# A change to a kernel

A Trainium2 kernel in raw Bass. Each change is traced through the code before it is run; then its result is given, and at the end why.

## The inputs

From the reference program:

~~~python
D_MODEL = 1024
BATCH = 1
SEQ = 2048
DEPTH = 2
DEC_BATCH = 8
DEC_SEQ = 4
PAST_LEN = 2048
PAGE_SIZE = 128
A_HEADS = 8
A_KV_HEADS = 2
A_GROUP = A_HEADS // A_KV_HEADS
A_HEAD_DIM = 64
WINDOW = 128
A_ROT_DIM = A_HEAD_DIM // 4
ROPE_THETA_A = 500000.0
B_HEADS = 4
B_DK = 128
B_DV = 128
RET_CHUNK = 128
ROPE_THETA_B = 10000.0
EPS = 1e-6
A_WIDTH = A_HEADS * A_HEAD_DIM
A_KV_WIDTH = A_KV_HEADS * A_HEAD_DIM
B_QK_WIDTH = B_HEADS * B_DK
B_V_WIDTH = B_HEADS * B_DV
MIX_WIDTH = A_WIDTH + B_V_WIDTH
SPLITS = (A_WIDTH, A_KV_WIDTH, A_KV_WIDTH, A_WIDTH, B_QK_WIDTH, B_QK_WIDTH, B_V_WIDTH, B_V_WIDTH)
IN_WIDTH = A_WIDTH + 2 * A_KV_WIDTH + A_WIDTH + 2 * B_QK_WIDTH + 2 * B_V_WIDTH
kernel_name = 'hymba_swa_sink_retention_step'
_drawn_inputs = setup_inputs
def setup_inputs(seed: int = 0) -> dict:
    key = jax.random.key(seed)
    ks = jax.random.split(key, 11)
    w_buf = min(WINDOW, PAST_LEN)
    f32 = jnp.float32
    return {
        'x_prompt': jax.random.normal(ks[0], (BATCH, SEQ, D_MODEL), f32),
        'x_sample': jax.random.normal(ks[1], (DEC_BATCH, DEC_SEQ, D_MODEL), f32),
        'cache_swa_k': jax.random.normal(ks[2], (DEPTH, DEC_BATCH, w_buf, A_KV_HEADS, A_HEAD_DIM), f32),
        'cache_swa_v': jax.random.normal(ks[3], (DEPTH, DEC_BATCH, w_buf, A_KV_HEADS, A_HEAD_DIM), f32),
        'state_ret': 0.5 * jax.random.normal(ks[4], (DEPTH, DEC_BATCH, B_HEADS, B_DK, B_DV), f32),
        'w_in': jax.random.normal(ks[5], (DEPTH, D_MODEL, IN_WIDTH), f32) * (D_MODEL ** -0.5),
        'w_out': jax.random.normal(ks[6], (DEPTH, MIX_WIDTH, D_MODEL), f32) * (MIX_WIDTH ** -0.5),
        'norm_g': 1.0 + 0.02 * jax.random.normal(ks[7], (DEPTH, D_MODEL), f32),
        'q_norm_g': 1.0 + 0.02 * jax.random.normal(ks[8], (DEPTH, A_HEAD_DIM), f32),
        'k_norm_g': 1.0 + 0.02 * jax.random.normal(ks[9], (DEPTH, A_HEAD_DIM), f32),
        'sinks': 0.5 * jax.random.normal(ks[10], (DEPTH, A_HEADS), f32),
    }
def setup_inputs(seed=0):
    import zlib
    import numpy as np
    out = dict(_drawn_inputs(seed))
    spreads = {}
    factors = {'q_norm_g': 8.0, 'sinks': 47.389}
    for name, (base, spread) in spreads.items():
        noise = np.random.default_rng([zlib.crc32(name.encode()), seed]).standard_normal(out[name].shape)
        drawn = base * np.exp(spread * noise) if base else spread * noise
        out[name] = jnp.asarray(drawn.astype(out[name].dtype))
    for name, factor in factors.items():
        out[name] = (out[name] * factor).astype(out[name].dtype)
    return out
~~~

## The kernel

This version passes the check below. Parts that the changes do not touch are left out, as marked.

~~~python
import concourse.bass as bass
from concourse import mybir
from contextlib import ExitStack
F32 = mybir.dt.float32
F16 = mybir.dt.float16
BF16 = mybir.dt.bfloat16
I32 = mybir.dt.int32
U16 = mybir.dt.uint16
ALU = mybir.AluOpType
ACT = mybir.ActivationFunctionType
AX = mybir.AxisListType
D_MODEL, SEQ, DEPTH, DEC_BATCH, DEC_SEQ, PAST = 1024, 2048, 2, 8, 4, 2048
# ... lines 13 to 20 left out
STEPS = TILES + 1
# ... lines 22 to 101 left out
class Step:
    def __init__(self, c, i=0):
        self.v, self.half, self.par = c + 2 * i, c // 2 + i, c % 2
        self.fixed = isinstance(i, int)
        self.sample = self.fixed and c == 0
        self.first = self.fixed and c == 1
# ... lines 108 to 128 left out
def trunk(nc, x_prompt, x_sample, cache_k, cache_v, state_ret, w_in, w_out, norm_g, q_g, k_g, sinks,
          rope_ap, rope_as, rope_bp, rope_bs, mask_a, mask_s, decay, decay_s, cols, ident,
          y_p, y_s, nk_p, nv_p, nst_p, nk_s, nv_s, nst_s, mixed):
    with ExitStack() as ctx:
# ... lines 133 to 140 left out
        land = sb("land", [P, 2, 2 * A_W + 2 * KV_W])
# ... lines 142 to 209 left out
        pe_piece, act_piece, dve_piece = sem("pe_piece"), sem("act_piece"), sem("dve_piece")
# ... lines 211 to 216 left out
        a_pt, a_po, a_pv, a_mx = sem("a_probsT"), sem("a_probsT_out"), sem("a_pv"), sem("a_mixed")
# ... lines 218 to 253 left out
        def m_banks(s):
            return XX if s.fixed and s.c < 2 else (TK, S0)
# ... lines 256 to 280 left out
        def hcols(s):
            return slice(s.col, s.col + s.rows) if s.fixed else bass.ds(s.col, P)
# ... lines 283 to 310 left out
        def _(pe):
# ... lines 312 to 331 left out
            def a_T(L, s):
                if s.sample:
                    pe.wait_ge(a_qk, an(L, s) + 1)
                    alone(pe, ckv_ld, (L + 1) * 32)
                    for g in range(A_KV):
                        for h in range(A_GROUP):
                            q, o = g * A_GROUP + h, (h * A_KV + g) * A_DIM
                            nc.tensor.transpose(TK[0:A_DIM, q * NS:(q + 1) * NS],
                                                land[0:NS, 0, o:o + A_DIM], eye[0:NS, 0:NS])
                        o = A_W + g * A_DIM
                        nc.tensor.transpose(TK[0:A_DIM, (A_HEADS + g) * NS:(A_HEADS + g + 1) * NS],
                                            land[0:NS, 0, o:o + A_DIM], eye[0:NS, 0:NS])
                    last = cached_keys(0)
                else:
                    if s.first:
                        pe.wait_ge(a_po, 2 * an(L, s))
                    pe.wait_ge(qk_lo, tn(L, s) + 1)
                    for i in range(A_HEADS):
                        nc.tensor.transpose(TK[:, :].bitcast(F16)[:, i * P:(i + 1) * P],
                                            q16[:, i, :, :].rearrange("p e d -> p (e d)"), eye16[:, :])
                    if not s.first:
                        pe.wait_ge(a_sm, 2 * an(L, s))
                    S16 = S0[:, :].bitcast(F16)
                    for g in range(A_KV):
                        nc.tensor.transpose(S16[:, g * P:(g + 1) * P], k16[:, g * P:(g + 1) * P], eye16[:, :])
                    for g in range(A_KV):
                        o = A_KV * P + g * A_DIM
                        last = nc.tensor.transpose(S16[0:A_DIM, (2 + g) * P:(3 + g) * P],
                                                   k16[:, o:o + A_DIM], eye16[:, :])
                last.then_inc(a_tk, 1)
# ... lines 362 to 366 left out
            def a_S(L, s, g):
                n = an(L, s)
                pe.wait_ge(a_te, n + 1)
                if not (s.sample and g == 0):
                    pe.wait_ge(a_sm, 2 * n + g)
                if s.sample:
                    if g == 1:
                        pe.wait_ge(a_po, 2 * n + 1)
                    lhs = qT[0:A_DIM, g * P:(g + 1) * P]
                    for q in range(2):
                        nc.tensor.matmul(SS[q][:, :], lhs, kts[0:A_DIM, q * 512:(q + 1) * 512],
                                         start=True, stop=True)
                    last = nc.tensor.matmul(TK[:, 0:NS], lhs, knew[0:A_DIM, g, :], start=True, stop=True)
                else:
                    for h in range(A_GROUP):
                        out = SS[h // 2][:, (h % 2) * 256:(h % 2) * 256 + 256]
                        q = (h * A_KV + g) * P
                        nc.tensor.matmul(out, qT16[:, q:q + P], kT_hi[:, g, :, :].rearrange("p b t -> p (b t)"),
                                         start=True, stop=False)
                        last = nc.tensor.matmul(out, qT16[0:A_DIM, q:q + P],
                                                kT_lo[:, g, :, :].rearrange("p b t -> p (b t)"),
                                                start=False, stop=True)
                last.then_inc(a_s, 1)
            def a_PT(L, s, g):
                if s.sample and g == 0:
                    pe.wait_ge(s_ce, L + 1)
                pe.wait_ge(a_ex, 2 * an(L, s) + g + 1)
                for q in range(8):
                    last = nc.tensor.transpose(XX[q // 4][:, (q % 4) * P:(q % 4 + 1) * P],
                                               prob[:, q * P:(q + 1) * P], eye[:, :])
                if s.sample:
                    last = nc.tensor.transpose(TK[0:NS, P:2 * P], prob[:, KEYS:KEYS + NS], eye[:, :])
                last.then_inc(a_pt, 1)
            def a_PV(L, s, g):
                n = an(L, s)
                if s.sample:
                    pe.wait_ge(a_po, 2 * n + g + 1)
                else:
                    pe.wait_ge(a_pl, 2 * tn(L, s) + g + 1)
                if not (s.sample and g == 0):
                    pe.wait_ge(a_mx, 2 * n + g)
                if s.sample:
                    for q in range(DEC_BATCH):
                        nc.tensor.matmul(OB[:, 0:A_DIM], pT[:, q * P:(q + 1) * P],
                                         cv[:, q, g * A_DIM:(g + 1) * A_DIM], start=(q == 0), stop=False)
                    o = A_W + KV_W + g * A_DIM
                    last = nc.tensor.matmul(OB[:, 0:A_DIM], pT[0:NS, KEYS:KEYS + P],
                                            land[0:NS, 0, o:o + A_DIM], start=False, stop=True)
                else:
                    for h in range(A_GROUP):
                        for q in range(2):
                            o = (h * 2 + q) * P
                            for e, ve in ((0, 0), (0, 1), (1, 0)):
                                last = nc.tensor.matmul(OB[:, h * A_DIM:(h + 1) * A_DIM], pT16[:, e, o:o + P],
                                                        v16[:, q, ve, g * A_DIM:(g + 1) * A_DIM],
                                                        start=(q == 0 and e == ve), stop=(q == 1 and e == 1))
                last.then_inc(a_pv, 1)
# ... lines 424 to 439 left out
            def b_OS(ph, L, s):
                n, b, r, st = bn(ph, L, s), lpar(ph, s), s.rows, state[hb(ph)]
                pe.wait_ge(b_dm, n + 1)
                pe.wait_ge(act_piece, apiece(ph, L, s, 1) + 1)
                if not s.sample:
                    pe.wait_ge(b_su, n)
                    pe.wait_ge(b_mx, n)
                else:
                    pe.wait_ge(sts_ld, (L * 2 + hb(ph) + 1) * 32)
                    if hb(ph) == 1:
                        pe.wait_ge(b_mx, n)
                    alone(pe, b_vb, L * 2 + hb(ph) + 1)
                for h in range(2):
                    v = land[0:r, b, 512 + h * P:512 + (h + 1) * P]
                    nc.tensor.matmul(OB[0:r, h * P:(h + 1) * P], stm[0:r, h * r:(h + 1) * r], v,
                                     start=True, stop=False)
                    if s.sample:
                        for q in range(DEC_BATCH):
                            last = nc.tensor.matmul(OB[0:r, h * P:(h + 1) * P], qtm[:, h, q * NS:(q + 1) * NS],
                                                    stS[:, h, q, :], start=False, stop=(q == DEC_BATCH - 1))
                    else:
                        last = nc.tensor.matmul(OB[0:r, h * P:(h + 1) * P], qkT[:, h * P:(h + 1) * P],
                                                st[:, h * P:(h + 1) * P], start=False, stop=True)
                for h in range(2):
                    k = land[0:r, b, (2 + h) * P:(3 + h) * P]
                    if s.sample:
                        for q, bk in enumerate(((S1, X0), (X1, S0))[h]):
                            last = nc.tensor.matmul(bk[:, :], k, vbd[0:r, h, 4 * q:4 * q + 4, :],
                                                    start=True, stop=True)
                    else:
                        last = nc.tensor.matmul(S1[:, h * P:(h + 1) * P], k, vd[:, b, h * P:(h + 1) * P],
                                                start=True, stop=True)
                last.then_inc(b_o, 1)
            def tr8(src, banks, r):
                for k in range(KT):
                    last = nc.tensor.transpose(banks[k // 4][:, (k % 4) * P:(k % 4) * P + r],
                                               src[0:r, k * P:(k + 1) * P], eye[0:r, 0:r])
                return last
            def o_Tm(L, s):
                alone(pe, o_ms, L * STEPS + s.v + 1)
                tr8(msc, m_banks(s), s.rows).then_inc(o_tm, 1)
            def h_T(L, s):
                n = hn(L, s)
                if not pro(L):
                    pe.wait_ge(h_lo, n)
                elif not (s.fixed and s.c < 2):
                    pe.wait_ge(h_lo, s.v - 1)
                alone(pe, h_xn, n + 1)
                tr8(xn_of(L, s), h_banks(L, s), s.rows).then_inc(h_t, 1)
            def step2(ph, L, s, f):
                for p in range(2):
                    for half in range(2):
                        proj(ph, L, s, p, half * KT // 2, (half + 1) * KT // 2)
                        for work in f[2 * p + half]:
                            work()
            def a_step(L, s, f):
                q = KT // 4
                proj("A", L, s, 0, 0, 2 * q)
                f[0]()
                proj("A", L, s, 0, 2 * q, 3 * q)
                f[1]()
                proj("A", L, s, 0, 3 * q, KT)
                f[2]()
                proj("A", L, s, 1, 0, KT)
                f[3]()
                proj("A", L, s, 2, 0, 3 * q)
# ... lines 506 to 522 stand in the diff
                    a_PT(L, s - 1, 0)
                    a_S(L, s - 1, 1)
                return [f0, f1, f2, f3, f4]
            def b_work(ph, L, s):
                return [[lambda: b_T(ph, L, s - 1)], [lambda: b_ST(ph, L, s - 1)],
                        [lambda: b_OS(ph, L, s - 1)], []]
            pe.wait_ge(id_ld, ID_LOADS * 16)
            for c in range(2):
                h_T(-1, Step(c))
            with pe.Fori(0, (STEPS - 3) // 2) as i:
                h_T(-1, Step(2, i))
                h_T(-1, Step(3, i))
            h_T(-1, Step(STEPS - 1))
            def layer(L, last):
                E = Step(STEPS - 1)
                pe.wait_ge(h_lo, (L + 1) * STEPS)
                pe.wait_ge(w_rd, wn(L, "A") + 1)
                nop = [lambda: None] * 5
                a_step(L, Step(0), nop)
                a_step(L, Step(1), a_work(L, Step(1), False))
                a_step(L, Step(2), a_work(L, Step(2)))
                with pe.Fori(0, (STEPS - 3) // 2) as i:
                    for c in (3, 4):
# ... lines 546 to 552 stand in the diff
                step2("B0", L, Step(1), [
                    [lambda: a_PV(L, E, 0), lambda: b_T("B0", L, Step(0))],
                    [lambda: a_PT(L, E, 1), lambda: b_ST("B0", L, Step(0))],
                    [lambda: a_PV(L, E, 1)],
                    [lambda: b_OS("B0", L, Step(0))]])
                for ph, lo in (("B0", 2), ("B1", 1)):
                    if ph == "B1":
                        pe.wait_ge(w_rd, wn(L, "B1") + 1)
                        step2("B1", L, Step(0), b_work("B0", L, E + 1))
                    for c in range(lo, 3):
                        step2(ph, L, Step(c), b_work(ph, L, Step(c)))
                    with pe.Fori(0, (STEPS - 3) // 2 - hb(ph)) as i:
                        for c in (3, 4):
                            step2(ph, L, Step(c, i), b_work(ph, L, Step(c, i)))
                step2("B1", L, E - 1, b_work("B1", L, E - 1))
                step2("B1", L, E, b_work("B1", L, E)[:3] + [[lambda: b_T("B1", L, E), lambda: o_Tm(L, Step(0))]])
                pe.wait_ge(w_rd, wn(L, "O") + 1)
                step2("O", L, Step(0), [
                    [lambda: b_ST("B1", L, E), lambda: o_Tm(L, Step(1))],
                    [lambda: b_OS("B1", L, E)], [], []])
                def o_work(s):
                    return [[] if s.fixed and s.c == STEPS - 1 else [lambda: o_Tm(L, s + 1)], [],
                            [] if last else [lambda: h_T(L, s - 1)], []]
                for c in (1, 2):
                    step2("O", L, Step(c), o_work(Step(c)))
                with pe.Fori(0, (STEPS - 5) // 2) as i:
                    for c in (3, 4):
                        step2("O", L, Step(c, i), o_work(Step(c, i)))
                step2("O", L, E - 1, o_work(E - 1))
                step2("O", L, E, o_work(E))
                if not last:
                    h_T(L, E)
            with pe.Fori(0, DEPTH - 1) as L:
                layer(L, False)
            layer(DEPTH - 1, True)
        @block.vector
        def _(v):
            V = nc.vector
            def rsqrt(ch, x, y, t):
                ch(V.tensor_scalar(y.bitcast(I32), x.bitcast(I32), 1, None, ALU.logical_shift_right))
                V.tensor_scalar(x, x, -0.5, None, ALU.mult)
                ch(V.tensor_scalar(y.bitcast(I32), y.bitcast(I32), -1.0, MAGIC, ALU.mult, ALU.add))
                for _ in range(NEWTON):
                    ch(V.tensor_tensor(t, y, y, ALU.mult))
                    ch(V.tensor_tensor(t, t, x, ALU.mult))
                    ch(V.scalar_tensor_tensor(out=y, in0=t, scalar=1.5, in1=y, op0=ALU.add, op1=ALU.mult))
            def bc(col, n):
                return col.broadcast_to([col.shape[0], n])
            def w_absmax(L, kind, half):
                v.wait_ge(w_ld[half], 64 * (wn(L, kind) + 3 + 2 * L))
                for k in range(4 * half, 4 * half + 4):
                    last = V.tensor_reduce(w_mx[:, k:k + 1], raw(kind, k), AX.X, ALU.max,
                                           apply_absolute_value=True)
                if half == 1:
                    ch = Chain(v, ch_wm, 2, wn(L, kind))
                    ch(last)
                    ch(V.tensor_tensor(w_mx[:, :], w_mx[:, :], ones[:, :] if kind == "O" else g_cur[:, :],
                                       ALU.mult))
                    V.tensor_reduce(w_m1[:, :], w_mx[:, :], AX.X, ALU.max,
                                    apply_absolute_value=True).then_inc(w_max, 1)
                    ch.end()
            def w_scale(L, kind):
                ch = Chain(v, ch_ws, 4, wn(L, kind))
                v.wait_ge(w_all, wn(L, kind) + 1)
                ch(V.tensor_scalar(w_q[:, :], w_am[:, :], TOP, TINY, ALU.mult, ALU.max))
                ch(V.reciprocal(w_s[:, :], w_q[:, :]))
                V.tensor_scalar(w_gs[:, :], ones[:, :] if kind == "O" else g_cur[:, :], w_s[:, 0:1], None,
# ... lines 620 to 661 left out
            def a_rotate(L, s, ch):
# ... lines 663 to 665 left out
                tab = t_ras[0:r, :, :] if s.sample else (
                    t_rap[:, s.tile, :, :] if s.fixed else
# ... lines 668 to 706 left out
            def a_plo(L, s, g):
                if s.sample:
                    return
                v.wait_ge(a_po, 2 * an(L, s) + g + 1)
                for q in range(2):
                    c = slice(q * 512, (q + 1) * 512)
                    last = V.scalar_tensor_tensor(out=pT16[:, 1, c], in0=XX[q][:, :], scalar=P_TOP,
                                                  in1=pT16[:, 0, c], op0=ALU.mult, op1=ALU.subtract)
                last.then_inc(a_pl, 1)
# ... lines 716 to 743 left out
            def a_mix(L, s, g):
# ... lines 745 to 752 left out
                v.wait_ge(a_pv, n + 1)
# ... lines 754 to 775 left out
            def b_rope(ph, L, s):
                r, b = s.rows, lpar(ph, s)
                v.wait_ge(pe_piece, piece(ph, L, s, 0) + 1)
                tab = t_rbs[0:r, :, :] if s.sample else (
                    t_rbp[:, s.tile, :, :] if s.fixed else
# ... lines 781 to 885 left out
                ch(V.tensor_scalar(xms[0:r, 0:1], xss[0:r, 0:1], 1.0 / D_MODEL, EPS, ALU.mult, ALU.add))
                y = xy[0:r, b:b + 1]
                rsqrt(ch, xms[0:r, 0:1], y, xt[0:r, 0:1])
                V.tensor_scalar(y, y, H_SCALE, None, ALU.mult).then_inc(h_rs, 1)
                ch.end()
            def h_rstd_pair(j):
                r, cols = (NS, slice(0, 1)) if j == 0 else (P, slice(0, 2))
                ch = Chain(v, ch_p, 1 + RSQRT_LINKS, j)
                v.wait_ge(h_sq, 2 * j + 1)
                ch(V.tensor_scalar(xms[0:r, cols], xss[0:r, cols], 1.0 / D_MODEL, EPS, ALU.mult, ALU.add))
                y = xy[0:r, 2 * (j % 2) + cols.start:2 * (j % 2) + cols.stop]
                rsqrt(ch, xms[0:r, cols], y, xt[0:r, cols])
                V.tensor_scalar(y, y, H_SCALE, None, ALU.mult).then_inc(h_rs, 1 if j == 0 else 2)
                ch.end()
            def w_convert(kind, k, n0):
                ch = Chain(v, ch_wd, 3 * len(CH[kind]), n0)
                for c, (_, n) in enumerate(CH[kind]):
                    t = w_tmp2[:, 0:n]
                    ch(V.tensor_scalar(t, raw(kind, k, c), w_gs[:, k:k + 1], None, ALU.mult))
                    ch(V.tensor_copy(w16(kind, k, c, 0), t))
                    ch(V.tensor_tensor(w16(kind, k, c, 1), t, w16(kind, k, c, 0), ALU.subtract))
                ch.end()
            E = Step(STEPS - 1)
            v.sem_inc(dve_piece, 1)
            V.memset(ones[:, :], 1.0)
            V.memset(r2[:, :], 0.0).then_inc(init, 1)
            v.wait_ge(init, 1)
            v.wait_ge(id_ld, ID_LOADS * 16)
            V.tensor_copy(eye16[:, :], eye[:, :])
            V.memset(kT_hi[:, :, :, :], 0.0)
            V.memset(kT_lo[:, :, :, :], 0.0)
            w_gain(0).then_inc(ch_l, 1)
            v.wait_ge(ch_l, 1)
            PAIRS = TILES // 2
            h_rstd_pair(0)
            h_rstd_pair(1)
            for j in range(1, PAIRS + 1):
                if j < PAIRS:
                    h_rstd_pair(j + 1)
                if j == 3:
                    w_scale(0, "A")
                h_lo_part(-1, Step(2 * j - 2))
                h_lo_part(-1, Step(2 * j - 1))
                if j in (1, 2):
                    w_absmax(0, "A", j - 1)
                if j > PAIRS - DVE_KT:
                    w_convert("A", KT - PAIRS + j - 1, j - 1 - PAIRS + DVE_KT)
            h_lo_part(-1, E)
            v.wait_ge(c_ld, CONST_LOADS * 16)
            def layer(L, last):
                V.tensor_copy(qk_g[:, :, :], qk_all[:, bass.ds(L, 1), :, :].rearrange("p o c d -> p (o c) d"))
                V.tensor_copy(sk[:, :], sk_all[:, bass.ds(L, 1), :].rearrange("p o k -> p (o k)"))
                V.tensor_scalar(nsk[:, :], sk_all[:, bass.ds(L, 1), :].rearrange("p o k -> p (o k)"), -1.0,
                                None, ALU.mult)
                V.tensor_copy(sks[:, :], sks_all[:, bass.ds(L, 1), :].rearrange("p o k -> p (o k)"))
                V.tensor_scalar(nsks[:, :], sks_all[:, bass.ds(L, 1), :].rearrange("p o k -> p (o k)"), -1.0,
                                None, ALU.mult).then_inc(ch_l, 1)
                v.wait_ge(ch_l, L * 2 + 2)
                ch = Chain(v, ch_g, 6, L)
                ch(V.tensor_reduce(g_mx[:, :], qk_g[:, :, :], AX.X, ALU.max, apply_absolute_value=True))
                ch(V.tensor_scalar(g_mx[:, :], g_mx[:, :], GAIN_MIN, None, ALU.max))
                ch(V.reciprocal(qk_s[:, :], g_mx[:, :]))
                ch(V.tensor_scalar(qk_s[:, :], qk_s[:, :], QK_TOP, None, ALU.mult))
                ch(V.tensor_scalar(unqk[:, 0:1], g_mx[:, 0:1], g_mx[:, 1:2], A_DIM ** -0.5 / QK_TOP ** 2,
                                   ALU.mult, ALU.mult))
                ch(V.tensor_scalar(unqk[:, 1:2], unqk[:, 0:1], -1.0, None, ALU.mult))
# ... lines 952 to 957 stand in the diff
                        a_mix(L, s - 2, 1)
                    if not s.sample:
                        a_vcopy(L, s - 1)
# ... lines 961 to 974 stand in the diff
                        w_absmax(L, "B0", c - 2)
                    if c == 4:
                        w_scale(L, "B0")
                with v.Fori(0, 6) as i:
# ... lines 979 to 984 stand in the diff
                V.memset(r1[:, 2048:2048 + 2 * 288], 0.0)
                b_rope("B0", L, s)
                a_plo(L, E, 0)
                a_softmax(L, E, 1)
                gate("B0", L, s, 1, 256, 768)
                a_mix(L, E, 0)
                s = Step(1)
                b_rope("B0", L, s)
                a_plo(L, E, 1)
                b_decay("B0", L, Step(0))
                a_mix(L, E, 1)
                b_vbd("B0", L, Step(0))
                gate("B0", L, s, 1, 256, 768)
                b_state("B0", L, Step(0))
                b_mix("B0", L, Step(0))
                def b_old(ph, s):
                    b_state(ph, L, s)
                    b_mix(ph, L, s)
                def b_step(ph, s):
                    if s.fixed and s.c == 1:
                        b_vbd(ph, L, s - 1)
                    b_decay(ph, L, s - 1)
                    b_rope(ph, L, s)
                    b_old(ph, s - 1)
                    gate(ph, L, s, 1, 256, 768)
                for ph, lo_c, nxt in (("B0", 2, "B1"), ("B1", 1, "O")):
                    if ph == "B1":
                        b_decay("B0", L, E)
                        b_rope("B1", L, Step(0))
                        b_old("B0", E)
                        gate("B1", L, Step(0), 1, 256, 768)
                    for c in range(lo_c, 5):
                        b_step(ph, Step(c))
                        if c in (2, 3):
                            w_absmax(L, nxt, c - 2)
                        if c == 4:
                            w_scale(L, nxt)
                    with v.Fori(0, 6 - hb(ph)) as i:
                        for c in (5, 6):
                            b_step(ph, Step(c, i))
                b_step("B1", E - 1)
                for c in range(2):
                    o_scale(L, Step(c))
                    o_unscale(L, Step(c))
                b_step("B1", E)
                o_mlo(L, Step(0))
                b_decay("B1", L, E)
                o_add(L, Step(0), 0)
                b_old("B1", E)
                o_add(L, Step(0), 1)
                o_mlo(L, Step(1))
                o_scale(L, Step(2))
                def o_step(s):
                    if not last:
                        h_rstd(L, s - 1)
                    if not (s.fixed and s.c == STEPS - 1):
                        v.wait_ge(dve_piece, piece("O", L, s - 1, 1) + 2)
                        o_unscale(L, s + 1)
                        o_mlo(L, s + 1)
                    if not (s.fixed and s.c >= STEPS - 2):
                        o_scale(L, s + 2)
                    o_add(L, s, 0)
                    if not last:
                        h_lo_part(L, s - 1)
                    o_add(L, s, 1)
                for c in range(1, 5):
                    o_step(Step(c))
                    if last:
                        continue
                    if c == 2:
                        w_gain(L + 1).then_inc(ch_l, 1)
                        v.wait_ge(ch_l, L * 2 + 3)
                        w_absmax(L + 1, "A", 0)
                    if c == 3:
                        w_absmax(L + 1, "A", 1)
                    if c == 4:
                        w_scale(L + 1, "A")
                with v.Fori(0, 5) as i:
                    for c in (5, 6):
                        o_step(Step(c, i))
                o_step(E - 1)
                o_step(E)
                if not last:
                    h_rstd(L, E)
                    h_lo_part(L, E)
            with v.Fori(0, DEPTH - 1) as L:
                layer(L, False)
            layer(DEPTH - 1, True)
        @block.scalar
        def _(act):
            A = nc.scalar
            def a_q(L, s):
                r = s.rows
                act.wait_ge(pe_piece, piece("A", L, s, 0) + 1)
                A.activation(sq[0:r, 0:A_W], bank("A", s, 0)[0:r, :], ACT.Square,
                             scale=cs["A"][0:r, 0:1]).then_inc(act_piece, 1)
            def a_kv(L, s):
                r, b, c = s.rows, s.par, cs["A"]
# ... lines 1083 to 1088 stand in the diff
                             scale=c[0:r, 0:1]).then_inc(act_piece, 1)
            def a_tanh(L, s):
                r = s.rows
                act.wait_ge(pe_piece, piece("A", L, s, 2) + 1)
                A.activation(land[0:r, s.par, A_W + 2 * KV_W:], bank("A", s, 2)[0:r, :], ACT.Tanh,
                             scale=cs["A"][0:r, 1:2]).then_inc(act_piece, 1)
            def a_tout(L, s):
                act.wait_ge(a_tk, an(L, s) + 1)
                if s.sample:
                    A.activation(qT[0:A_DIM, 0:A_HEADS * NS], TK[0:A_DIM, 0:A_HEADS * NS], ACT.Copy)
                    A.activation(knew[0:A_DIM, :, :].rearrange("p g n -> p (g n)"),
                                 TK[0:A_DIM, A_HEADS * NS:(A_HEADS + A_KV) * NS], ACT.Copy)
                    last = cached_keys_out()
                else:
                    S16 = S0[:, :].bitcast(F16).rearrange("p (q t) -> p q t", t=P)
                    A.activation(kT_hi[:, :, s.par, :], S16[:, 0:2, :], ACT.Copy)
                    A.activation(kT_lo[:, :, s.par, :], S16[0:A_DIM, 2:4, :], ACT.Copy)
                    last = A.activation(qT16, TK[:, :].bitcast(F16), ACT.Copy)
                last.then_inc(a_te, 1)
            def a_hi(L, s):
                act.wait_ge(a_qk, an(L, s) + 1)
                q, k = (land[:, s.par, o:o + w].rearrange("p (h d) -> p h d", d=A_DIM)
                        for o, w in ((0, A_W), (A_W, KV_W)))
                A.activation(q16[:, :, 0, :], q, ACT.Copy, scale=qk_s[:, 0:1])
                kh = k16[:, 0:A_KV * P].rearrange("p (g d) -> p g d", d=P)
                for e in range(2):
                    last = A.activation(kh[:, :, e * A_DIM:(e + 1) * A_DIM], k, ACT.Copy, scale=qk_s[:, 1:2])
                last.then_inc(qk_hi, 1)
            def cached_keys_out():
                for q in range(2):
                    last = A.activation(kts[0:A_DIM, q * 512:(q + 1) * 512], XX[q][0:A_DIM, :], ACT.Copy)
                return last
            def a_exp(L, s, g):
                act.wait_ge(a_sm, 2 * an(L, s) + g + 1)
                if s.sample:
                    A.activation(prob[:, :], prob[:, :], ACT.Exp, scale=A_DIM ** -0.5, bias=nm[:, g, 0:1],
                                 accum_out=rsum[:, g, 0:1])
                else:
                    for h in range(A_GROUP):
                        x = prob[:, h * 256:(h + 1) * 256]
                        A.activation(x, x, ACT.Exp, scale=unqk[:, 0:1], bias=nm[:, g, h:h + 1],
                                     accum_out=rsum[:, g, h:h + 1])
                w = 1 if s.sample else A_GROUP
                A.activation(es[:, g, 0:w], sd[:, g, 0:w], ACT.Exp).then_inc(a_ex, 1)
            def a_pout(L, s, g):
                act.wait_ge(a_pt, 2 * an(L, s) + g + 1)
                for q in range(2):
                    c = slice(q * 512, (q + 1) * 512)
                    if s.sample:
                        A.activation(pT[:, c], XX[q][:, :], ACT.Copy)
                    else:
                        last = A.activation(pT16[:, 0, c], XX[q][:, :], ACT.Copy, scale=P_TOP)
                if s.sample:
                    last = A.activation(pT[0:NS, KEYS:KEYS + P], TK[0:NS, P:2 * P], ACT.Copy)
                last.then_inc(a_po, 1)
            def b_vg(ph, L, s):
                r, b, c = s.rows, lpar(ph, s), cs[ph]
                act.wait_ge(pe_piece, piece(ph, L, s, 1) + 1)
                if ph == "B0" and s.fixed and s.c == 1:
                    act.wait_ge(kv_out, (L + 1) * 32)
                src = bank(ph, s, 1)
                A.activation(land[0:r, b, 512:768], src[0:r, 0:256], ACT.Copy, scale=c[0:r, 0:1])
                k = 4 if s.sample else 2
                for h in range(2):
                    A.activation(vd[0:r, b, h * P:(h + 1) * P], src[0:r, h * P:(h + 1) * P], ACT.Copy,
                                 scale=c[0:r, k + h:k + h + 1])
                A.activation(land[0:r, b, 768:1024], src[0:r, 256:512], ACT.Tanh,
# ... lines 1156 to 1165 left out
                    last = A.activation(qkT[:, :], TK[:, :], ACT.Copy)
                last.then_inc(b_te, 1)
            def b_squares(ph, L, s):
                r = s.rows
                act.wait_ge(b_o, bn(ph, L, s) + 1)
                for h in range(2):
                    last = A.activation(osq[0:r, h * P:(h + 1) * P], OB[0:r, h * P:(h + 1) * P], ACT.Square,
                                        accum_out=oss[0:r, h:h + 1])
                last.then_inc(b_sq, 1)
            def o_mscale(L, s):
                r, b, n = s.rows, s.par, L * STEPS + s.v
                act.wait_ge(o_sc, n + 1)
                if not s.sample:
                    act.wait_ge(o_tm, n)
                A.activation(msc[0:r, :], mxt[0:r, b, :], ACT.Copy, scale=minv[0:r, b:b + 1]).then_inc(o_ms, 1)
            def hi(banks, r, dst, ready):
                for q, bk in enumerate(banks):
                    src = bk[:, :].rearrange("p (k t) -> p k t", t=P)[:, :, 0:r]
                    A.activation(dst(q), src, ACT.Copy).then_inc(ready, 1)
            def o_mhi(L, s):
                act.wait_ge(o_tm, L * STEPS + s.v + 1)
                m = mT[s.par]
                hi(m_banks(s), s.rows, lambda q: m[:, 4 * q:4 * q + 4, 0, 0:s.rows], o_hi)
            def h_squares(L, s):
                r = s.rows
                if pro(L):
                    act.wait_ge(x4_ld[s.ring], 16 * (s.turn + 1))
                    x, out, col = x4[0:r, s.ring, :], xsq, 0 if s.par or s.sample else 1
                    if not s.sample:
                        act.wait_ge(h_sq, s.v)
                else:
                    act.wait_ge(dve_piece, piece("O", L, s, 1) + 2)
                    x, out, col = xt_[0:r, s.par, :], xn, 0
                    act.wait_ge(h_t, hn(L, s))
                A.activation(out[0:r, :], x, ACT.Square, accum_out=xss[0:r, col:col + 1]).then_inc(h_sq, 1)
            def h_norm(L, s):
                r, col = s.rows, s.par
                x = xt_[0:r, s.par, :]
                if pro(L):
                    x, col = x4[0:r, s.ring, :], 0 if s.sample else (2, 3, 0, 1)[(s.c - 1) % 4]
                    if not (s.fixed and s.c < 2):
                        act.wait_ge(h_t, s.v - 1)
                act.wait_ge(h_rs, hn(L, s) + 1)
                A.activation(xn_of(L, s)[0:r, :], x, ACT.Copy, scale=xy[0:r, col:col + 1]).then_inc(h_xn, 1)
            def h_hi_part(L, s):
                act.wait_ge(h_t, hn(L, s) + 1)
                hi(h_banks(L, s), s.rows, lambda q: hT[:, 0, 4 * q:4 * q + 4, hcols(s)], h_hi)
            E = Step(STEPS - 1)
            act.wait_ge(init, 1)
            def pair(a, b, before, following=()):
                h_norm(-1, a)
                for s in following:
                    h_squares(-1, s)
                h_hi_part(-1, before)
                h_norm(-1, b)
                h_hi_part(-1, a)
            h_squares(-1, early(0))
            h_norm(-1, early(0))
            h_squares(-1, early(1))
            h_squares(-1, early(2))
            pair(early(1), early(2), early(0), (early(3), early(4)))
            with act.Fori(0, (STEPS - 5) // 4) as i:
                for c in (3, 5):
                    pair(early(c, i), early(c + 1, i), early(c - 1, i), (early(c + 2, i), early(c + 3, i)))
            pair(early(STEPS - 2), early(STEPS - 1), early(STEPS - 3))
            h_hi_part(-1, E)
# ... lines 1232 to 1241 stand in the diff
                        a_exp(L, s - 1, 0)
                        if (s - 1).sample:
                            act.wait_ge(s_ct, L + 1)
                            cached_keys_out().then_inc(s_ce, 1)
                        a_pout(L, s - 1, 0)
                        a_exp(L, s - 1, 1)
                        a_hi(L, s)
                    a_tanh(L, s)
                for c in range(3):
                    a_step(Step(c))
# ... lines 1252 to 1259 stand in the diff
                a_exp(L, E, 1)
                b_tout("B0", L, Step(0))
                a_pout(L, E, 1)
                b_vg("B0", L, Step(1))
                b_squares("B0", L, Step(0))
                def b_step(ph, s):
                    b_tout(ph, L, s - 1)
                    b_squares(ph, L, s - 1)
                    b_vg(ph, L, s)
                for ph, lo_c in (("B0", 2), ("B1", 1)):
                    if ph == "B1":
                        b_tout("B0", L, E)
                        b_squares("B0", L, E)
                        b_vg("B1", L, Step(0))
                    for c in range(lo_c, 3):
                        b_step(ph, Step(c))
                    with act.Fori(0, (STEPS - 3) // 2 - hb(ph)) as i:
                        for c in (3, 4):
                            b_step(ph, Step(c, i))
                b_step("B1", E - 1)
                o_mscale(L, Step(0))
                b_step("B1", E)
                b_tout("B1", L, E)
                o_mhi(L, Step(0))
                o_mscale(L, Step(1))
                b_squares("B1", L, E)
                act.wait_ge(st_out, (L + 1) * 64 + 64)
                o_mhi(L, Step(1))
                o_mscale(L, Step(2))
                def o_step(s):
                    if not last:
                        h_squares(L, s - 1)
                    if not (s.fixed and s.c == STEPS - 1):
                        o_mhi(L, s + 1)
                    if not last:
                        h_norm(L, s - 1)
                    if not (s.fixed and s.c >= STEPS - 2):
                        o_mscale(L, s + 2)
                    if not last:
                        h_hi_part(L, s - 1)
                for c in range(1, 3):
                    o_step(Step(c))
                with act.Fori(0, (STEPS - 5) // 2) as i:
                    for c in (3, 4):
                        o_step(Step(c, i))
                o_step(E - 1)
                o_step(E)
                if not last:
                    h_squares(L, E)
                    h_norm(L, E)
                    h_hi_part(L, E)
            with act.Fori(0, DEPTH - 1) as L:
                layer(L, False)
            layer(DEPTH - 1, True)
        @block.gpsimd
        def _(pool):
            G = nc.gpsimd
            def convert(L, kind, done, kts=KT):
                alone(pool, w_max, wn(L, kind) + 1)
                G.partition_all_reduce(w_am[:, :], w_m1[:, :], P, bass.bass_isa.ReduceOp.max).then_inc(w_all, 1)
                pool.wait_ge(w_sc, wn(L, kind) + 1)
                ch = Chain(pool, ch_wp, 1, done * 3)
                for k in range(kts):
                    for c, (c0, n) in enumerate(CH[kind]):
                        g = w_gs[:, k:k + 1].broadcast_to([P, n])
                        t = w_tmp[:, 0:n]
# ... lines 1326 to 1347 left out
        def _(sp):
            def xs(s, prompt, sample):
                return sample if s.sample else (
                    prompt[s.col:s.col + P, :] if s.fixed else prompt[bass.ds(s.col, P), :])
            def load_x(L, s, prompt, sample):
                sp.dma_start(xt_[0:s.rows, s.par, :], xs(s, prompt, sample)).then_inc(x_ld[s.par], 16)
            def mixed_rows(s):
                return slice(s.col, s.col + s.rows) if s.fixed else bass.ds(s.col, P)
# ... lines 1356 to 1525 left out
~~~

## The check

Each version is built for the chip and then run in the instruction-level simulator with its race detector on. The run must end, and the outputs must be finite and agree with the reference within bounds. A version can fail by a data race, a semaphore race, a deadlock, NaN or inf, wrong values, a read of memory that it has not written, or a refusal by the build. The simulator fills memory that was never written with NaN and refuses most reads of bytes that still belong to an earlier tile.

## Change 1, to the kernel above

~~~diff
--- before.py
+++ after.py
@@ -506,17 +506,22 @@
                 f[4]()
                 proj("A", L, s, 2, 3 * q, KT)
             def a_work(L, s, old=True):
+                late = old and not (s - 2).sample
                 def f0():
+                    pass
+                def f1():
                     if old:
                         a_PV(L, s - 2, 0)
+                    if old and not late:
                         a_PT(L, s - 2, 1)
-                def f1():
                     a_T(L, s - 1)
+                    if late:
+                        a_PT(L, s - 2, 1)
                 def f2():
+                    a_S(L, s - 1, 0)
+                def f3():
                     if old:
                         a_PV(L, s - 2, 1)
-                    a_S(L, s - 1, 0)
-                def f3():
                     if (s - 1).sample:
                         cached_keys(1).then_inc(s_ct, 1)
                 def f4():
@@ -546,7 +551,7 @@
                         a_step(L, Step(c, i), a_work(L, Step(c, i)))
                 pe.wait_ge(w_rd, wn(L, "B0") + 1)
                 step2("B0", L, Step(0), [
-                    [lambda: a_PV(L, E - 1, 0), lambda: a_PT(L, E - 1, 1), lambda: a_T(L, E)],
+                    [lambda: a_PV(L, E - 1, 0), lambda: a_T(L, E), lambda: a_PT(L, E - 1, 1)],
                     [lambda: a_PV(L, E - 1, 1), lambda: a_S(L, E, 0)],
                     [],
                     [lambda: a_PT(L, E, 0), lambda: a_S(L, E, 1)]])
@@ -952,6 +957,8 @@
                 ch.end()
                 def a_step(s):
                     a_land_q(L, s)
+                    if not (s.fixed and s.c < 2):
+                        a_plo(L, s - 2, 1)
                     if not s.sample:
                         a_softmax(L, s - 1, 0)
                     if not (s.fixed and s.c < 2):
@@ -961,14 +968,13 @@
                     ch = a_land_k(L, s)
                     if not s.sample:
                         a_softmax(L, s - 1, 1)
-                        a_plo(L, s - 1, 0)
                     a_rotate(L, s, ch)
                     if not s.sample:
+                        a_plo(L, s - 1, 0)
                         a_lo(L, s)
                     gate("A", L, s, 2, A_W, A_W + 2 * KV_W)
                     if not s.sample:
                         a_mix(L, s - 1, 0)
-                        a_plo(L, s - 1, 1)
                 for c in range(5):
                     a_step(Step(c))
                     if c in (2, 3):
@@ -979,6 +985,7 @@
                     for c in (5, 6):
                         a_step(Step(c, i))
                 s = Step(0)
+                a_plo(L, E - 1, 1)
                 a_mix(L, E - 1, 1)
                 a_vcopy(L, E)
                 a_softmax(L, E, 0)
@@ -1083,6 +1090,7 @@
                 act.wait_ge(pe_piece, piece("A", L, s, 1) + 1)
                 if s.fixed and s.c == 2:
                     act.wait_ge(kvs_out, (L + 1) * 256)
+                    act.wait_ge(a_pv, 2 * L * STEPS + 2)
                 src = bank("A", s, 1)
                 A.activation(sq[0:r, A_W:A_W + KV_W], src[0:r, 0:KV_W], ACT.Square, scale=c[0:r, 0:1])
                 A.activation(land[0:r, b, A_W + KV_W:A_W + 2 * KV_W], src[0:r, KV_W:2 * KV_W], ACT.Copy,
@@ -1232,10 +1240,13 @@
             def layer(L, last):
                 def a_step(s):
                     tail, old = not s.sample, not (s.fixed and s.c < 2)
-                    if old:
+                    late = old and not (s - 2).sample
+                    if old and not late:
                         a_pout(L, s - 2, 1)
                     if tail:
                         a_tout(L, s - 1)
+                    if late:
+                        a_pout(L, s - 2, 1)
                     a_q(L, s)
                     a_kv(L, s)
                     if tail:
@@ -1252,8 +1263,8 @@
                 with act.Fori(0, (STEPS - 3) // 2) as i:
                     for c in (3, 4):
                         a_step(Step(c, i))
+                a_tout(L, E)
                 a_pout(L, E - 1, 1)
-                a_tout(L, E)
                 a_exp(L, E, 0)
                 a_pout(L, E, 0)
                 b_vg("B0", L, Step(0))
~~~

### Trace

1. Hunks in the diff's order.
- PE `a_work`: f0 empties. `a_PV(s-2,0)` (bank OB), `a_PT(s-2,1)` (XX) and `a_T(s-1)` (TK, S0) share f1, with the PT after T when `late`. `a_S(s-1,0)` is f2; `a_PV(s-2,1)` moves to f3.
- PE tail: T(E) goes before PT(E-1,1).
- DVE: `a_plo(.,1)` moves from the end of step s-1 to after `a_land_q(s)`; `a_plo(s-1,0)` moves behind `a_rotate`; `a_plo(E-1,1)` is added after the loop.
- ACT `a_kv`: one more wait, `a_pv`, at c == 2.
- ACT `a_step` and its tail: `a_tout(s-1)` before `a_pout(s-2,1)` when late.

2. Which trips are late? Step 1 passes `old=False`, so `(s - 2).sample` is never evaluated. Step 2: s-2 is Step(0), the sample, so not late: PE runs PV(0,0), PT(0,1), T(1), and ACT runs pout(0,1), tout(1). Step 3: s-2 is Step(1), late. In the loops `fixed` is false, hence `sample` is false and they are late. PE and ACT use the same condition, so their orders match.

3. Step 2 for a cycle. T(1) is `first` and waits `a_po` for both sample pouts. PT(0,1) precedes it on PE, and ACT runs pout(0,1) before tout(1). The condition `late` keeps the old order exactly here. S(1,0) waits `a_te` from tout(1) and `a_sm` from the sample softmaxes of DVE step 1. No cycle.

4. Middle trip, s = 7, queue by queue. PE f1: PV(5,0) needs `a_pl` of plo(5,0), now in DVE step 6 after rotate, and `a_mx` of mix(4,1), also step 6. T(6) needs `qk_lo` from `a_lo(6)`, before the gate and before mix(5,0). Its `a_sm` comes from softmax(5,1) in step 6. PT(5,1) needs `a_ex` from exp(5,1), ACT step 6. S(6,0) needs tout(6), the first work of ACT step 7. Nothing up to piece (7,0) needs DVE step 7.

5. Can `a_plo(5,1)` after `a_land_q(7)` block? If land_q waits on piece (7,0), that piece now ends before PV(5,1), which is in f3. In the former order PV(5,1) stood ahead of that piece; moving it away is what makes the new plo place possible. plo(5,1) waits pout(5,1), which follows tout(6) on ACT and needs no piece of step 7. Then PV(5,1) needs plo(5,1) and mix(5,0), both reachable; mix(5,1) follows, then land_k(7). ACT exp(6,0) needs softmax(6,0), which needs only S(6,0). The queues advance.

6. `a_plo(s-1,0)` behind rotate: it waits pout(s-1,0), which needs PT(s-1,0) in f4, after f3. ACT runs exp, pout, exp(s-1,1), then `a_hi(s)`, which waits for `a_qk`. softmax(s-1,1) and rotate both stand before or independent of this plo. `a_lo(s)` follows it. Closed.

7. XX hazards. PT(s-2,1) overwrites XX that plo(s-2,0) reads: PV(s-2,0), earlier in f1, waits `a_pl` at 2*tn+1. PT(s-1,0) in f4 overwrites XX that plo(s-2,1) reads: PV(s-2,1) in f3 waits 2*tn+2. plo itself waits `a_po`, so ACT and DVE are not in the bank together. For the sample, `a_po` in PV does the same work.

8. pT16: pout(s-2,1) overwrites what PV(s-2,0) reads. PT(s-2,1) is after that PV on PE, and the Trainium skill states that MATMULs complete in program order, so `a_pt` covers it. pout(s-1,0) and plo(s-1,0) follow PT(s-1,0), which is after PV(s-2,1). Safe.

9. prob: softmax(s-1,0) overwrites what PT(s-2,1) reads. S(s-1,0) in f2 is after PT in f1, and softmax has to consume S. TK and S0: T(s-1) waits for `a_sm` on S0, S(s-1,0) waits for `a_te`; a prompt PT does not touch TK.

10. `land`: the sample's PV(0,1) reads `land[0:NS, 0, o:...]`, V columns. `a_kv` of Step(2) has par 0 and writes those columns after piece (2,1), now ahead of f3. Is this a race? The new wait `2 * L * STEPS + 2` has the value after PV(0,0) and PV(0,1) of layer L, as an(L, Step(0)) = L*STEPS. PV(0,1) needs pout(0,1), earlier on ACT, and mix(0,0), so there is no cycle. For prompts PV reads v16 instead; the vcopy(s-2) read is in DVE step s-1 before softmax(s-2,1), ordered through `a_lo(s-1)` and T.

11. v16 and the gate columns. vcopy(s-1) runs after mix(s-2,1), which waits for PV(s-2,1). `a_tanh(s)` overwrites the gate of s-2 that mix(s-2,1) may read; `a_hi(s)` ahead of it waits for rotate(s), which is after that mix. rsum[:,1] and es[:,1]: exp(s-1,1) needs softmax(s-1,1), also after mix(s-2,1).

12. Tail, E = 16. DVE loops reach step 16 (0 to 4, then 5 to 16), whose plo is for 14. mix(15,0) takes PV(15,0) in the B0 slot 0. Then the added plo(15,1) takes pout(15,1), PV(15,1) in slot 1 follows, and mix(15,1) next. ACT runs tout(16), pout(15,1), matching T(16), PT(15,1). Each plo occurs once and `a_pl` counts stay in order.

13. One ordering weakens: piece (s,0) no longer implies `a_mx` of mix(s-2,0), so `a_land_q(s)` may start sooner behind that mix on DVE. It, like the aliasing of pT and cv, depends on lines left out; no printed line shows a shared scratch read.

14. The riskiest new access is `a_kv` at Step(2) against PV(0,1), closed by the added `a_pv` wait. No printed wait lacks its producer. The forecast is a pass, with some doubt left by the hidden land_q and mix code.

Verdict before the run: it passes the check (chance of passing: 84 in 100).

### Result

The version passed the check.

## Why change 1 passed

A near version failed with a data race:

~~~text
RaceCondition: Single-core race (core 0)
WRITE(land) without proper synchronization with prior op READ(land) which is PE instruction #416, but this WRITE is only synchronized with PE instructions through #407.
Prior Instruction I-434 :  PE Matmult out=[dt.float32@OB_set:[[512, 128], [1, 64]]] in=[dt.float32@land_set+704:[[2560, 32], [1, 64]], dt.float32@r2_set+4256:[[4384, 32], [1, 128]]] start_tensor_calc=False stop_tensor_calc=True tile_size=(32, 128) tile_position=(0, 0)  update:S[a_pv]++1
[cut]
~~~

From that version to this one:

~~~diff
--- before.py
+++ after.py
@@ -1091,4 +1091,5 @@
                 if s.fixed and s.c == 2:
                     act.wait_ge(kvs_out, (L + 1) * 256)
+                    act.wait_ge(a_pv, 2 * L * STEPS + 2)
                 src = bank("A", s, 1)
                 A.activation(sq[0:r, A_W:A_W + KV_W], src[0:r, 0:KV_W], ACT.Square, scale=c[0:r, 0:1])
~~~

The move of `a_PV(L, s - 2, 1)` from `f2` to `f3` is where this could break. In `a_step`, `f2()` stands before `proj("A", L, s, 1, 0, KT)` and `f3()` after it. While the call was in `f2`, the wait of `a_kv` on `piece("A", L, s, 1)` also covered that PV. Now it does not.

For the sample the PV reads V straight from `land[0:NS, 0, o:o + A_DIM]`. With g = 1, `o` is 512 + 128 + 64 = 704, the `land_set+704` of the message's prior read I-434, which raises `a_pv`. At `Step(2)`, again parity 0, `a_kv` writes columns 640 to 767 of the same half. The message prints no writer in full, so `a_kv` is the likely one. Its ordering reached PE only through #407, and the read is #416.

The added `act.wait_ge(a_pv, 2 * L * STEPS + 2)` is met only after both sample PVs of layer L. It closes no cycle: `a_pout` of the sample's group 1 is earlier on ACT, and `a_mix` of its group 0 needs no ACT work of step 2. Prompt PVs read `v16`, so one wait per layer is enough. The deciding rule comes from the message: a write must be synchronized with the prior read.

On a chip. No chip run of this version is shown, and a pass in the simulator leaves that open.

The trace in hindsight. The forecast was right, and step 10 decided it: it names the `land` read, the `a_kv` write and the new wait, with the right value.

Step 5 is false in "In the former order PV(5,1) stood ahead of that piece". `f2()` follows `proj("A", L, s, 0, 3 * q, KT)`, so PV(5,1) already stood behind piece (7,0); it was ahead of piece (7,1). The clause that follows in step 5, "moving it away is what makes the new plo place possible", falls with it: a wait on piece (7,0) did not depend on PV(5,1) in the former order either.

Step 13 repeats this in "piece (s,0) no longer implies `a_mx` of mix(s-2,0)". Piece (s,0) did not imply it before either; the ordering lost is that of piece (s,1).

Step 13 also left a doubt on left-out lines of `a_land_q`, `pT` and `cv`. The run shows no fault there in the simulator.

To carry over. When a matmul moves past the end of a projection piece whose semaphore another engine waits on, list the buffers it reads directly and check each later overwrite that relied on that piece. Check the special step apart, here the sample, which reads `land` where prompts read a copy.
